# Start-up order and array warm-up in `setup`, ScalarE ordering in the first FFN's streamed opening, and grouping of the final output stores

A Trainium2 kernel in Tile, reviewed for correctness before it was run.

## The reference

~~~python
import jax, jax.numpy as jnp
from jax import lax
import numpy as np
D_MODEL = 1024
BATCH = 1
SEQ = 512
DEPTH = 2
CHUNK = 64
Q_BLOCK = 128
RMS_EPS = 1e-6
D_FF = 2816
POOL_WINDOWS = (2, 4, 8, 16)
POOL_GROUP = D_MODEL // 8
POOL_WIDTH = POOL_GROUP * len(POOL_WINDOWS)
FOX_HEADS = 8
FOX_HEAD_DIM = D_MODEL // (2 * FOX_HEADS)
FOX_WIDTH = FOX_HEADS * FOX_HEAD_DIM
AB_IN = POOL_WIDTH + 3 * FOX_WIDTH + FOX_HEADS
AB_MIX = POOL_WIDTH + FOX_WIDTH
MLA_HEADS = 16
MLA_NOPE = 64
MLA_ROPE = 32
MLA_V = 64
MLA_Q_LORA = 256
MLA_KV_LORA = 128
MLA_IN = MLA_Q_LORA + MLA_KV_LORA + MLA_ROPE
ROPE_THETA = 10000.0
N_EVEN = (DEPTH + 1) // 2
N_ODD = DEPTH // 2
kernel_name = 'hybrid_pool_fox_mla_macaron_encoder'
def rms_norm(x, g):
    xf = x.astype(jnp.float32)
    y = xf * lax.rsqrt(jnp.mean(xf * xf, axis=-1, keepdims=True) + RMS_EPS)
    return (y * g.astype(jnp.float32)).astype(x.dtype)
def swiglu(x, w_gate, w_up, w_down):
    return (jax.nn.silu(x @ w_gate) * (x @ w_up)) @ w_down
def rope_tables(positions):
    inv_freq = ROPE_THETA ** (-jnp.arange(0, MLA_ROPE, 2, dtype=jnp.float32) / MLA_ROPE)
    ang = positions.astype(jnp.float32)[..., None] * inv_freq
    return jnp.cos(ang), jnp.sin(ang)
def apply_rope(x, cos, sin):
    xf = x.astype(jnp.float32)
    half = xf.shape[-1] // 2
    x1, x2 = xf[..., :half], xf[..., half:]
    return jnp.concatenate([x1 * cos - x2 * sin, x2 * cos + x1 * sin], axis=-1).astype(x.dtype)
def blocked_attention(q, k, v, scale, chunk, log_decay=None):
    b, s, h, dk = q.shape
    dv = v.shape[-1]
    nb = s // Q_BLOCK
    q = q * scale
    qb = q.reshape(b, nb, Q_BLOCK, h, dk).transpose(1, 0, 2, 3, 4)
    k_chunk = jnp.arange(s) // chunk
    xs = (qb, jnp.arange(nb))
    if log_decay is not None:
        fk = log_decay.transpose(0, 2, 1)
        fqb = log_decay.reshape(b, nb, Q_BLOCK, h).transpose(1, 0, 3, 2)
        xs = xs + (fqb,)
    def attend(args):
        q_blk, blk = args[0], args[1]
        logits = jnp.einsum('bqhd,bkhd->bhqk', q_blk, k).astype(jnp.float32)
        if log_decay is not None:
            logits = logits + (args[2][..., None] - fk[:, :, None, :])
        t_pos = blk * Q_BLOCK + jnp.arange(Q_BLOCK)
        allowed = k_chunk[None, :] <= (t_pos // chunk)[:, None]
        logits = jnp.where(allowed, logits, -jnp.inf)
        p = jax.nn.softmax(logits, axis=-1)
        return jnp.einsum('bhqk,bkhd->bqhd', p.astype(v.dtype), v)
    out = lax.map(attend, xs)
    return out.transpose(1, 0, 2, 3, 4).reshape(b, s, h, dv)
def pool_mixer(u, w_pool, pool_scale):
    s = u.shape[1]
    cs = jnp.cumsum(u.astype(jnp.float32), axis=1)
    t_count = jnp.arange(s) + 1
    outs = []
    for g, w in enumerate(POOL_WINDOWS):
        lo, hi = g * POOL_GROUP, (g + 1) * POOL_GROUP
        cs_g = cs[..., lo:hi]
        lagged = jnp.pad(cs_g, ((0, 0), (w, 0), (0, 0)))[:, :s]
        count = jnp.minimum(t_count, w).astype(jnp.float32)[None, :, None]
        diff = (cs_g - lagged) / count - u[..., lo:hi].astype(jnp.float32)
        outs.append(diff.astype(u.dtype) @ w_pool[g])
    return jnp.concatenate(outs, axis=-1) * pool_scale
def pool_fox_mixer(h, w_in, b_forget, w_pool, pool_scale, w_out):
    b, s, _ = h.shape
    proj = h @ w_in
    o1 = POOL_WIDTH
    o2 = o1 + FOX_WIDTH
    o3 = o2 + FOX_WIDTH
    o4 = o3 + FOX_WIDTH
    u = proj[..., :o1]
    q = proj[..., o1:o2].reshape(b, s, FOX_HEADS, FOX_HEAD_DIM)
    k = proj[..., o2:o3].reshape(b, s, FOX_HEADS, FOX_HEAD_DIM)
    v = proj[..., o3:o4].reshape(b, s, FOX_HEADS, FOX_HEAD_DIM)
    f_logit = proj[..., o4:] + b_forget
    y_pool = pool_mixer(u, w_pool, pool_scale)
    log_f = jax.nn.log_sigmoid(f_logit.astype(jnp.float32))
    cum_log_f = jnp.cumsum(log_f, axis=1)
    y_fox = blocked_attention(q, k, v, FOX_HEAD_DIM ** -0.5, 1, cum_log_f)
    y = jnp.concatenate([y_pool, y_fox.reshape(b, s, FOX_WIDTH)], axis=-1)
    return y @ w_out
def mla_mixer(h, cos, sin, w_in, q_norm, kv_norm, w_q_b, w_kv_b, w_out):
    b, s, _ = h.shape
    proj = h @ w_in
    c_q = proj[..., :MLA_Q_LORA]
    c_kv = proj[..., MLA_Q_LORA:MLA_Q_LORA + MLA_KV_LORA]
    k_rope = apply_rope(proj[..., MLA_Q_LORA + MLA_KV_LORA:], cos, sin)
    q = (rms_norm(c_q, q_norm) @ w_q_b).reshape(b, s, MLA_HEADS, MLA_NOPE + MLA_ROPE)
    q_rope = apply_rope(q[..., MLA_NOPE:], cos[:, :, None, :], sin[:, :, None, :])
    qk = jnp.concatenate([q[..., :MLA_NOPE], q_rope], axis=-1)
    kv = (rms_norm(c_kv, kv_norm) @ w_kv_b).reshape(b, s, MLA_HEADS, MLA_NOPE + MLA_V)
    k = jnp.concatenate(
        [kv[..., :MLA_NOPE], jnp.broadcast_to(k_rope[:, :, None, :], (b, s, MLA_HEADS, MLA_ROPE))],
        axis=-1)
    v = kv[..., MLA_NOPE:]
    y = blocked_attention(qk, k, v, (MLA_NOPE + MLA_ROPE) ** -0.5, CHUNK)
    return y.reshape(b, s, MLA_HEADS * MLA_V) @ w_out
def setup_inputs(seed: int = 0) -> dict:
    key = jax.random.key(seed)
    ks = jax.random.split(key, 20)
    def normal(k, shape, scale):
        return scale * jax.random.normal(k, shape, jnp.float32)
    x = normal(ks[0], (BATCH, SEQ, D_MODEL), 1.0)
    start = jax.random.randint(ks[1], (BATCH, 1), 0, 64, dtype=jnp.int32) * CHUNK
    positions = (start + jnp.arange(SEQ, dtype=jnp.int32)[None, :]).astype(jnp.int32)
    norm_ffn = 1.0 + normal(ks[2], (DEPTH, 2, D_MODEL), 0.05)
    norm_mix = 1.0 + normal(ks[3], (DEPTH, D_MODEL), 0.05)
    norm_final = 1.0 + normal(ks[4], (D_MODEL,), 0.05)
    ffn_w_gate = normal(ks[5], (DEPTH, 2, D_MODEL, D_FF), D_MODEL ** -0.5)
    ffn_w_up = normal(ks[6], (DEPTH, 2, D_MODEL, D_FF), D_MODEL ** -0.5)
    ffn_w_down = normal(ks[7], (DEPTH, 2, D_FF, D_MODEL), D_FF ** -0.5)
    ab_w_in = normal(ks[8], (N_EVEN, D_MODEL, AB_IN), D_MODEL ** -0.5)
    ab_b_forget = jax.random.uniform(ks[9], (N_EVEN, FOX_HEADS), jnp.float32, 1.0, 6.0)
    pool_w = normal(ks[10], (N_EVEN, len(POOL_WINDOWS), POOL_GROUP, POOL_GROUP), POOL_GROUP ** -0.5)
    pool_scale = 1.0 + normal(ks[11], (N_EVEN, POOL_WIDTH), 0.1)
    ab_w_out = normal(ks[12], (N_EVEN, AB_MIX, D_MODEL), AB_MIX ** -0.5)
    mla_w_in = normal(ks[13], (N_ODD, D_MODEL, MLA_IN), D_MODEL ** -0.5)
    mla_q_norm = 1.0 + normal(ks[14], (N_ODD, MLA_Q_LORA), 0.05)
    mla_kv_norm = 1.0 + normal(ks[15], (N_ODD, MLA_KV_LORA), 0.05)
    mla_w_q_b = normal(ks[16], (N_ODD, MLA_Q_LORA, MLA_HEADS * (MLA_NOPE + MLA_ROPE)), MLA_Q_LORA ** -0.5)
    mla_w_kv_b = normal(ks[17], (N_ODD, MLA_KV_LORA, MLA_HEADS * (MLA_NOPE + MLA_V)), MLA_KV_LORA ** -0.5)
    mla_w_out = normal(ks[18], (N_ODD, MLA_HEADS * MLA_V, D_MODEL), (MLA_HEADS * MLA_V) ** -0.5)
    return {'x': x, 'positions': positions, 'norm_ffn': norm_ffn, 'norm_mix': norm_mix,
            'norm_final': norm_final, 'ffn_w_gate': ffn_w_gate, 'ffn_w_up': ffn_w_up,
            'ffn_w_down': ffn_w_down, 'ab_w_in': ab_w_in, 'ab_b_forget': ab_b_forget,
            'pool_w': pool_w, 'pool_scale': pool_scale, 'ab_w_out': ab_w_out,
            'mla_w_in': mla_w_in, 'mla_q_norm': mla_q_norm, 'mla_kv_norm': mla_kv_norm,
            'mla_w_q_b': mla_w_q_b, 'mla_w_kv_b': mla_w_kv_b, 'mla_w_out': mla_w_out}
def reference(x, positions, norm_ffn, norm_mix, norm_final, ffn_w_gate, ffn_w_up, ffn_w_down,
              ab_w_in, ab_b_forget, pool_w, pool_scale, ab_w_out,
              mla_w_in, mla_q_norm, mla_kv_norm, mla_w_q_b, mla_w_kv_b, mla_w_out):
    cos, sin = rope_tables(positions)
    h = x
    for layer in range(DEPTH):
        h = h + 0.5 * swiglu(rms_norm(h, norm_ffn[layer, 0]), ffn_w_gate[layer, 0],
                             ffn_w_up[layer, 0], ffn_w_down[layer, 0])
        hn = rms_norm(h, norm_mix[layer])
        i = layer // 2
        if layer % 2 == 0:
            h = h + pool_fox_mixer(hn, ab_w_in[i], ab_b_forget[i], pool_w[i], pool_scale[i], ab_w_out[i])
        else:
            h = h + mla_mixer(hn, cos, sin, mla_w_in[i], mla_q_norm[i], mla_kv_norm[i],
                              mla_w_q_b[i], mla_w_kv_b[i], mla_w_out[i])
        h = h + 0.5 * swiglu(rms_norm(h, norm_ffn[layer, 1]), ffn_w_gate[layer, 1],
                             ffn_w_up[layer, 1], ffn_w_down[layer, 1])
    return rms_norm(h, norm_final)
_drawn_inputs = setup_inputs
def setup_inputs(seed=0):
    import zlib
    import numpy as np
    out = dict(_drawn_inputs(seed))
    spreads = {}
    factors = {'mla_q_norm': 8.0, 'mla_kv_norm': 6.9}
    for name, (base, spread) in spreads.items():
        noise = np.random.default_rng([zlib.crc32(name.encode()), seed]).standard_normal(out[name].shape)
        drawn = base * np.exp(spread * noise) if base else spread * noise
        out[name] = __import__('jax').numpy.asarray(drawn.astype(out[name].dtype))
    for name, factor in factors.items():
        out[name] = (out[name] * factor).astype(out[name].dtype)
    return out
~~~

## The kernel before

This version passed the check below.

Parts that the change does not touch are left out, as marked.

~~~python
import math
from contextlib import ExitStack, contextmanager
from itertools import cycle
import concourse.bass as bass
import concourse.tile as tile
from concourse import bass_utils, mybir
from concourse._compat import with_exitstack
from concourse.masks import make_identity
F32 = mybir.dt.float32
F32R = mybir.dt.float32r
I32 = mybir.dt.int32
BF16 = mybir.dt.bfloat16
AF = mybir.ActivationFunctionType
ALU = mybir.AluOpType
AX = mybir.AxisListType
P = 128
S = 512
D = 1024
KC = D // P
TB = S // P
FF = 2816
NF = FF // P
N_FFN = 4
WINDOWS = (2, 4, 8, 16)
FOX_HEADS = 8
MLA_HEADS = 16
FOX_SCALE = 64 ** -0.5
MLA_SCALE = 96 ** -0.5
EPS = 1e-6
MASKED = 1e38
C_FFN = 0
C_MIX = 32
C_FIN = 48
C_QN = 56
C_KVN = 58
C_PS = 59
C_BF = 63
C_INV = 95
C_SGN = 96
N_PAR = 97
ROUND = 1.5 * 2.0 ** 23
TWO_PI = (
# ... lines 43 to 50 left out
K_ORDER = (0, 2, 4, 6, 1, 3, 5, 7)
H = S // 2
SOON = 400
MLA_GROUPS = ((0, 2), (2, 4), (4, 8))
EARLY = 1
GROUPS = ((0,), (1, 2), (3, 4), (5, 6), (7, 8), (9, 10))
SCORE_AT = ((1, 384), (2, 0), (1, 0), (0, 0))
PT_AT = ((0, 0), (1, 0), (2, 0), (1, 384))
PT_COLS = (512, 512, 256)
PAIR_CHUNKS = {6: ("q", 1), 7: ("k", 1), 9: ("q", 2), 10: ("k", 2), 12: ("q", 3), 13: ("k", 3)}
POOL_CHUNKS = {8: 0, 11: 1, 14: 2, 15: 3}
AB_ROWS = ((4, 5, 0, 1), (6, 2, 3, 7))
BETWEEN = ((6, 7), (8,), (9, 10), (11,), (12, 13), (14,), (), (15,))
HALVES = (slice(0, 64), slice(64, P))
def side_by_side(tile):
    v = tile.rearrange("p s n -> p (s n)")[:, 0:S].rearrange("p (q s c) -> p q s c", s=4, c=64)
    return v[:, :, ::3, :], v[:, :, 1:3, :]
BANKS = dict(px=2, py=1, pz=2, pa=2, pc=1)
MIXER_BANKS = dict(pa=("pa", "pa", "pc"), pb=("pz", "pz", "py"), pc=("px",))
class Trunk:
    def __init__(self, ctx, tc, d, out):
# ... lines 72 to 77 left out
        self.dram = ctx.enter_context(
            tc.tile_pool(name="dram", bufs=2, space=bass.MemoryType.DRAM)
        )
        self.state = ctx.enter_context(tc.tile_pool(name="state", bufs=1))
        self.psum = ctx.enter_context(
            tc.tile_pool(name="psum", bufs=1, space=bass.MemoryType.PSUM)
        )
        self.wpool = ctx.enter_context(tc.tile_pool(name="weights", bufs=4))
# ... lines 86 to 93 left out
        self.rstdB = self.keep([P, S], F32, "rstdB")
        self.par = self.keep([P, N_PAR], F32, "par")
    @contextmanager
    def behind(self):
        with ExitStack() as stack:
            for ins in self.last:
                stack.enter_context(self.tc.issue_after(ins.ins))
            yield
    def soon(self):
        return self.tc.high_priority(SOON)
    def keep(self, shape, dt, name):
        return self.state.tile(shape, dt, name=name, tag=name)
# ... lines 106 to 108 left out
    def bank(self, tag):
        tag = next(self.tags[tag])
        return self.psum.tile([P, S], F32, name=self.name(tag), tag=tag, bufs=BANKS[tag])
    def banks(self, **tags):
        self.tags = {tag: cycle(t) for tag, t in tags.items()}
    def ring(self, tag, bufs, shape=(P, S)):
        return self.state.tile(list(shape), F32, name=self.name(tag), tag=tag, bufs=bufs)
    def temp(self, dt=F32, tag="t", bufs=4, shape=(P, S)):
        if tag == "t" and not self.temps:
            return self.ring("sq", 2)
        return self.pool.tile(
            list(shape), dt, name=self.name(tag), tag=tag, bufs=self.temps if tag == "t" else bufs
        )
    def hi(self, out, in_, scale=1.0):
        return self.nc.scalar.activation(out, in_, AF.Copy, scale=scale)
    def lo(self, out, in_, hi, scale=None):
        nc = self.nc
        if scale is None:
            return nc.vector.tensor_tensor(out, in_, hi.bitcast(F32), op=ALU.subtract)
        else:
            return nc.vector.scalar_tensor_tensor(
                out, in_, scale, hi.bitcast(F32), op0=ALU.mult, op1=ALU.subtract
            )
    def pe(self, ins):
        if self.ordered:
            self.tc.keep_in_program_order(ins)
    def mm3(self, out, ah, al, bh, bl, start, stop, **kw):
        mm = self.nc.tensor.matmul
        self.pe(mm(out, ah, bh, start=start, stop=False, **kw))
        mm(out, ah, bl, start=False, stop=False, **kw)
        mm(out, al, bh, start=False, stop=stop, **kw)
    def rawtile(self):
        return self.wpool.tile([P, 8, P], F32, name=self.name("raw"), tag="raw", bufs=3)
    def load(self, src, piece=8, blocks=8):
        raw = self.rawtile()
        for b0 in range(0, blocks, piece):
            b1 = min(b0 + piece, blocks)
            self.nc.sync.dma_start(
                raw[:, b0:b1, :].rearrange("p b m -> p (b m)"), src[:, b0 * P : b1 * P]
            )
        return raw
    def wtile(self, tag):
        return self.wpool.tile([P, 8, P], F32R, name=self.name(tag), tag=tag)
    def split(self, raw, piece=8, blocks=8, pool=False):
        nc = self.nc
        wh, wl = self.wtile("wh"), self.wtile("wl")
        for b0 in range(0, blocks, piece):
            r, h, l = (
                x[:, b0 : min(b0 + piece, blocks), :].rearrange("p b m -> p (b m)")
                for x in (raw, wh, wl)
            )
            if pool:
                self.hi(h, r)
                n = h.shape[1]
                for c in range(0, n, S):
                    cs = slice(c, min(c + S, n))
                    nc.gpsimd.tensor_tensor(
                        l[:, cs], r[:, cs], h[:, cs].bitcast(F32), op=ALU.subtract
                    )
            else:
                self.hi(h, r)
                self.lo(l, r, h)
        return wh, wl
    def unit(self, src, blocks=8, piece=8, pool=False):
        return self.split(self.load(src, piece, blocks), piece, blocks, pool)
    def setup(self):
        nc, d = self.nc, self.d
        k = self.keep
        self.warm = k([P, 1], F32, "warm")
        nc.gpsimd.memset(self.warm, 0.0)
        nc.scalar.activation(self.warm, self.warm, AF.Sqrt)
        nc.sync.dma_start(self.par, d["par"])
        self.ident = k([P, P], F32, "ident")
        make_identity(nc, self.ident)
        self.eps = k([P, 2], F32, "eps")
        nc.gpsimd.memset(self.eps[:, 0:1], EPS)
        nc.gpsimd.memset(self.eps[:, 1:2], 4.0 * EPS)
        self.ones = k([P, P], F32, "ones")
        nc.gpsimd.memset(self.ones, 1.0)
        self.ident_b = k([P, P], BF16, "ident_b")
        nc.vector.tensor_copy(self.ident_b, self.ident)
        self.ones_r = k([P, P], F32R, "ones_r")
        nc.vector.tensor_copy(self.ones_r, self.ones)
    def setup_tables(self):
        nc, d, k = self.nc, self.d, self.keep
        t = self.temp()
        nc.gpsimd.affine_select(
            out=t[:, :P], in_=self.ones, pattern=[[1, P]], compare_op=ALU.is_ge, fill=0.0,
            base=0, channel_multiplier=-1,
        )
        self.tri = k([P, P], F32R, "tri")
        nc.vector.tensor_copy(self.tri, t[:, :P])
        t = self.temp()
        nc.vector.tensor_scalar(t[:, :P], self.tri.bitcast(F32), MASKED, None, op0=ALU.mult)
        c = self.temp()
        nc.vector.scalar_tensor_tensor(
            c[:, :P], self.ident, -MASKED, t[:, :P], op0=ALU.mult, op1=ALU.add
        )
        self.causal = k([P, 2 * P], BF16, "causal")
        for n in range(2):
            nc.vector.tensor_copy(self.causal[:, n * P : (n + 1) * P], c[:, :P])
        self.sel8 = k([P, FOX_HEADS], F32, "sel8")
        nc.vector.tensor_tensor(
            self.sel8, self.ident[:, 0:8], self.ident[:, 32:40], op=ALU.add
        )
        for c in (64, 96):
            nc.vector.tensor_tensor(
                self.sel8, self.sel8, self.ident[:, c : c + 8], op=ALU.add
            )
        self.part = k([P, 16], F32, "part")
        nc.gpsimd.iota(
            self.part, pattern=[[1, 16]], base=1, channel_multiplier=0,
            allow_small_or_imprecise_dtypes=True,
        )
        nc.vector.reciprocal(self.part, self.part)
        self.f = k([P, KC, FOX_HEADS], F32, "f")
        nc.sync.dma_start(self.f.rearrange("p c m -> p (c m)"), d["w_f"])
    def rope_tables(self):
        nc, r = self.nc, self.rope
        vec = nc.vector
        n, nh = self.ring("sq", 2), self.ring("sq", 2)
        nc.sync.dma_start(r.bitcast(I32), self.d["positions"])
        steps = [
            lambda: nc.gpsimd.memset(self.chunked, 0.0),
            lambda: nc.gpsimd.memset(self.chunked[0:64, :, 64:P], MASKED),
            lambda: vec.tensor_copy(r, r.bitcast(I32)),
            lambda: vec.tensor_scalar(
                r, r, self.par[:, C_INV : C_INV + 1], None, op0=ALU.mult
            ),
        ]
# ... lines 239 to 256 left out
        ts(r, r, PI32, -PI32, ALU.min, ALU.max)
        sign = self.par[:, C_SGN : C_SGN + 1]
        def angles():
            for q in range(4):
                rows = slice(32 * q, 32 * q + 32)
                if q in (0, 3):
# ... lines 263 to 265 left out
                    )
                else:
                    vec.tensor_scalar(r[rows, :], r[rows, :], sign[rows, :], None, op0=ALU.mult)
        steps.append(angles)
        steps.append(lambda: nc.scalar.activation(r, r, AF.Sin))
        return steps
    def square_into(self, src, first, last=False, part=slice(0, S), by=None):
        nc, acc = self.nc, self.acc[:, part]
        if first:
            nc.scalar.activation(acc, src, AF.Square)
            self.squares = [acc]
        else:
            sq = self.ring("sq", 2)[:, part]
            ins = nc.scalar.activation(sq, src, AF.Square)
            if last:
                self.last.append(ins)
            if last and part != slice(0, S):
                self.squares.append(sq)
            else:
                by = by or (nc.vector if last else nc.gpsimd)
                by.tensor_tensor(acc, acc, sq, op=ALU.add)
    def prep(self, c, col):
        g = self.par[:, col + c : col + c + 1]
        self.hi(self.xh[c], self.h[c], scale=g)
        return self.lo(self.xl[c], self.h[c], self.xh[c], scale=g)
    def stats(self, n, rstdB, then=None):
        return self.sums(n, then)(rstdB)
    def table(self, func, after):
        with self.tc.issue_after(after.ins):
            self.nc.scalar.activation(self.warm, self.warm, func)
    def sums(self, n, then=None, above=None):
# ... lines 297 to 299 left out
        for i, sq in enumerate(self.squares):
            for t in range(blocks):
                self.pe(nc.tensor.matmul(ps[:, t : t + 1], sq[:, t * P : (t + 1) * P],
                                         self.ones[:, 0:1], start=i == 0 and t == 0,
                                         stop=i == n_sq - 1, skip_group_check=True))
        ms, root, rr, rt = (
# ... lines 306 to 308 left out
        if above is None:
# ... lines 310 to 314 left out
            if then is not None:
                self.table(then, squared)
        else:
            nc.vector.scalar_tensor_tensor(
                ms, ps[:, 0:blocks], 1.0 / n, above, op0=ALU.mult, op1=ALU.add
# ... lines 320 to 328 left out
        def spread(rstdB):
            pb = self.bank("pc")[:, 0 : blocks * P]
            for t in range(blocks):
                self.pe(nc.tensor.matmul(
                    pb[:, t * P : (t + 1) * P], rt[:, t : t + 1].to_broadcast([P, P]),
                    self.ident, start=True, stop=True,
# ... lines 335 to 345 left out
    def ffn(self, f, col, next_col, start=False, rope=False):
        nc, d = self.nc, self.d
        with self.tc.tile_pool(name=self.name("ffn"), bufs=1) as pool:
            self.banks(**{tag: (tag,) for tag in BANKS})
            def tile_(tag, bufs, shape, dt=F32):
                return pool.tile(list(shape), dt, name=self.name(tag), tag=tag, bufs=bufs)
# ... lines 352 to 354 left out
            down = []
            steps = self.rope_tables() if rope else []
            def fill():
                if steps and self.mark:
                    with self.tc.issue_after(self.mark.ins):
                        steps.pop(0)()
                if down:
# ... lines 362 to 365 left out
            def unit(s, blocks=8):
# ... lines 367 to 369 left out
                elif self.turn:
                    wh, wl = self.wtile("wh"), self.wtile("wl")
                else:
                    wh, wl = (tile_(tag, 2, (P, 8, P), F32R) for tag in ("vh", "vl"))
                self.hi(flat(wh), flat(s))
# ... lines 375 to 395 left out
            def rights(n):
                xs = ((self.xh, self.xl), (self.eh, self.el))
                out = []
                for p in range(4):
                    if n < 4:
                        c, t = 2 * p + n // 2, n % 2
                        out.append([x[c][:, t * H : (t + 1) * H] for x in xs[0]])
                    else:
                        out.append([x[p][:, n - 4, :] for x in xs[1]])
                return out
            b11, t1, b21, b22, t2, t3, t4 = (rights(n) for n in range(7))
            def seven(left, t, ahead):
# ... lines 408 to 411 left out
                )
                px, py, pz = self.bank("px"), self.bank("py"), self.bank("pz")
                x, y, z = (b[:, 0:H] for b in (px, py, pz))
                product(px, wa, 0, b11, True, False)
                with self.soon():
                    act(c11, x, AF.Copy)
                product(py, wa, 4, b21, True, True)
                with self.soon():
                    tt(c11, c11, y, op=ALU.add)
# ... lines 421 to 423 left out
                    act(c22, z, AF.Copy)
                product(px, ws, 4, t2, False, False)
                with self.soon():
                    act(c21, x, AF.Copy)
                tt(c11, c11, rB[:, 0:H], op=ALU.mult)
                if self.held:
                    self.held -= 1
                else:
                    fill()
                product(pz, wb, 4, t4, False, True)
                with self.soon():
                    tt(c21, c21, z, op=ALU.add)
                product(px, wb, 0, t1, False, False)
                with self.soon():
                    tt(c22, c22, x, op=ALU.add)
                tt(t[:, 1, :], t[:, 1, :], rB, op=ALU.mult)
                fill()
                product(px, wr, 0, b22, False, True)
                with self.soon():
                    tt(c12, x, rB[:, H:S], op=ALU.mult)
            def eight(run, t, tags, each=lambda: None):
                for m in range(2):
                    ps = self.project(*self.unit(run[m]), K_ORDER, tag=tags[m])
                    with self.soon():
                        nc.vector.tensor_tensor(t[:, m, :], ps, rB, op=ALU.mult)
                    each()
            def begin():
                raws = [self.rawtile() for _ in range(3)] + [tile_("s", 1, (P, 8, P))]
                ws = [(self.wtile("wh"), self.wtile("wl")) for _ in raws]
                banks = [self.bank(tag) for tag in ("pa", "px", "pa", "pz")]
                runs = d["w_gu"][f, 0:2].rearrange("m i p n -> p (m i) n")
                for b, c in enumerate(K_ORDER):
                    k, r0 = b // 2, b % 2 * 4
                    nc.sync.dma_start(self.h[c], d["x"][:, c, :])
                    nc.sync.dma_start(
                        raws[k][:, r0 : r0 + 4, :], runs[:, :, b * P : (b + 1) * P]
                    )
                    self.prep(c, col)
                    x, h, l = (flat(y[:, r0 : r0 + 4, :]) for y in (raws[k], *ws[k]))
                    self.hi(h, x)
                    self.lo(l, x, h)
                    for r in range(4):
                        wh, wl = (y[:, r0 + r, :] for y in ws[k])
                        self.mm3(banks[r], wh, wl, self.xh[c], self.xl[c], b == 0, b == KC - 1)
                    if b:
                        self.square_into(self.h[K_ORDER[b - 1]], b == 1, by=nc.vector)
                self.square_into(self.h[c], False, True)
                self.settle()
                return banks
            def right_factors():
                late = []
                for p in range(4):
                    x, t = (tile_(tag, 4, (P, 2, S), F32R).bitcast(F32) for tag in ("hh", "hl"))
                    for m in range(2):
                        c = 2 * p + m
                        self.hi(x[:, m, :], self.h[c], scale=self.par[:, col + c : col + c + 1])
                    x11, x12, x21, x22 = (x[:, m, i : i + H] for m in range(2) for i in (0, H))
                    t = t.rearrange("p a (b n) -> p (a b) n", b=2)
                    if p % 2 == 0:
                        d1 = flat(tile_("sh", 2, (P, 4, P), F32R).bitcast(F32))
                    d = d1[:, p % 2 * H : (p % 2 + 1) * H]
                    tt = nc.vector.tensor_tensor
                    tt(d, x12, x11, op=ALU.subtract)
                    tt(t[:, 0, :], x22, d, op=ALU.subtract)
                    tt(t[:, 1, :], x22, x12, op=ALU.subtract)
                    tt(t[:, 2, :], x21, t[:, 0, :], op=ALU.subtract)
                    with ExitStack() as stack:
                        if start:
                            stack.enter_context(self.tc.issue_after(self.root.ins))
                        self.hi(self.eh[p], t[:, 0:3, :])
                    self.lo(self.el[p], t[:, 0:3, :], self.eh[p])
                    late.append((t1[p], d))
                def finish():
                    for (th, tl), t in late:
                        self.hi(th, t)
                        self.lo(tl, t, th)
                return finish
            runs = iter(range(NF))
            def downs(hid, keep=False):
                n = 2 * len(hid)
                ws = {}
                def chunk(c, part=slice(0, S)):
                    r, b = c * n // 8, c * n % 8
                    if r not in ws:
                        ws[r] = unit(self.load(d["w_dn"][f, next(runs)]))
# ... lines 509 to 521 left out
                return [lambda c=c: chunk(c) for c in range(KC)]
            plain = 2 if start else 1
            quads = [(n, i) for n in range(plain, NF // 2) for i in range(2)]
            def run(n, i):
# ... lines 526 to 531 left out
            for group in GROUPS:
                hid = []
                self.held = 2 if group is GROUPS[-1] else 0
                for n in group:
                    gu = []
                    for i in range(2):
# ... lines 538 to 541 left out
                        elif n:
                            with self.tc.issue_after(self.root.ins):
                                eight(run(n, i), t, ("px", "pz"), fill)
                        elif start:
# ... lines 546 to 552 left out
                            if i == 0:
                                with self.behind():
                                    finish = right_factors()
                        else:
                            eight(run(n, i), t, (("pa", "pa"), ("px", "pz"))[i])
                            if i == 0:
# ... lines 559 to 563 left out
                    if n == plain - 1:
                        with ExitStack() as stack:
                            if start:
                                stack.enter_context(self.tc.issue_after(out.ins))
                            ahead()
                    g, u = gu
                    made = nc.vector.tensor_tensor(u, u, g, op=ALU.mult)
                    hh, hl = tile_("hh", 4, (P, 2, S), F32R), tile_("hl", 4, (P, 2, S), F32R)
                    hidden = self.hi(hh, u)
                    self.lo(hl, u, hh)
                    hid.append((hh, hl))
                    if start and n == 1:
                        with self.tc.issue_after(made.ins):
                            self.setup_tables()
                    if n == plain - 1:
                        finish()
                if group is not GROUPS[-1]:
                    while down:
                        fill()
                    down = downs(hid)
            self.table(AF.Sqrt, hidden)
            while down:
                fill()
            if next_col == C_FIN:
                self.finish(downs(hid, True))
                return
            down = downs(hid)
            for c in range(KC):
                fill()
                self.next(c, next_col)
            self.pending = True
    def finish(self, down):
        nc = self.nc
        for n in range(2):
            part = slice(n * H, (n + 1) * H)
            for c in range(KC):
                down[c](part)
                h = self.h[c][:, part]
                with self.soon():
                    self.square_into(h, c == 0, c == KC - 1, part)
                    self.hi(h, h, scale=self.par[:, C_FIN + c : C_FIN + c + 1])
            with self.soon():
                r = self.rstdB[:, part]
                pb = self.stats(D, r)
                for cs in ((0, 1, 2), (6, 7), (3, 4, 5)):
                    for c in cs:
                        h = self.h[c][:, part]
                        if c > 5:
                            nc.gpsimd.tensor_tensor(h, h, r, op=ALU.mult)
                        else:
                            nc.vector.tensor_tensor(h, h, pb, op=ALU.mult)
                    cs = slice(cs[0], cs[-1] + 1)
                    nc.sync.dma_start(self.out[:, cs, part], self.hs[:, cs, part])
    def next(self, c, col):
        with self.soon():
            self.last = [self.prep(c, col)]
            self.square_into(self.h[c], c == 0, c == KC - 1)
    def project(self, wh, wl, order=tuple(range(KC)), at=None, then=None, tag="pa"):
        ps = self.bank(tag)
        for b, k in enumerate(order):
            if b == at:
                then()
            self.mm3(ps, wh[:, b, :], wl[:, b, :], self.xh[k], self.xl[k],
                     b == 0, b == KC - 1)
        self.settle()
        return ps
    def out_project(self, src, yh, yl, next_col, order=tuple(range(KC))):
        for c in range(KC):
            wh, wl = self.unit(src[c])
            ps = self.bank("pa")
            for k in order:
                self.mm3(ps, wh[:, k, :], wl[:, k, :], yh[k], yl[k],
                         k == order[0], k == order[-1])
            with self.soon():
                self.nc.vector.tensor_tensor(self.h[c], ps, self.h[c], op=ALU.add)
            self.next(c, next_col)
        self.pending = True
    def part_project(self, src, yh, yl):
        n = len(yh)
        ws = {}
        def block(b):
            r = b // 8
            if r not in ws:
                ws[r] = self.unit(src[r], pool=True)
# ... lines 648 to 655 left out
    def scores(self, block, mask):
        banks = [self.bank("pb") for _ in range(3)]
        out = [None] * TB
        for i in (3, 2, 0, 1):
# ... lines 660 to 662 left out
            if i != 2:
                c1 = c0 + P * (i + 1)
                n = P if i else 2 * P
                self.pe(self.nc.tensor.matmul(
                    banks[bank][:, c1 - n : c1], self.ident_b, mask[:, :n],
                    start=False, stop=True, skip_group_check=True,
                ))
        return out
    def probabilities(self, pool, sc, e, last):
        nc = self.nc
        def small(tag, n=1):
            return pool.tile([P, n, TB], F32, name=self.name(tag), tag=tag, bufs=3)
# ... lines 675 to 678 left out
        pr = [pool.tile([P, S], F32, name=self.name("pr"), tag="pr", bufs=4) for _ in range(3)]
        for i in (3, 2, 0, 1):
            bank, ps, cs = sc[i]
            nc.vector.tensor_reduce(mn[:, i : i + 1], ps[:, cs], op=ALU.min, axis=AX.X)
        for i in (3, 2, 0, 1):
            bank, ps, cs = sc[i]
            self.exp = nc.scalar.activation(
                pr[bank][:, cs], ps[:, cs], AF.Exp, bias=mn[:, i : i + 1],
                scale=-1.0, accum_out=sm[:, i : i + 1],
            )
        if e and last:
            self.over.append(self.sums_of.pop(0))
        elif e:
            sm = self.sums_of.pop(0)
            over = pool.tile([P, 32], F32, name=self.name("over"), tag="over", bufs=2)
            turned = pool.tile([P, 32], F32, name=self.name("turned"), tag="turned", bufs=2)
# ... lines 695 to 697 left out
            row = self.dram.tile([2, S], F32, name=self.name("row"), tag="row", bufs=2)
            for b in range(4):
                nc.sync.dma_start(
                    row.rearrange("e (t b c) -> b (e t) c", b=4, c=32)[b],
                    turned[32 * b : 32 * b + 8, :],
                )
            for n, rows in enumerate(HALVES):
                nc.sync.dma_start(self.acc[rows, :], row[n, :].partition_broadcast(64))
            self.over.append(None)
        return pr
    def divided(self, y):
# ... lines 709 to 715 left out
        for t in range(TB):
            for e, rows in enumerate(HALVES):
                self.pe(nc.tensor.matmul(
                    ps[rows, t * P : (t + 1) * P], sm[:, e, t : t + 1].to_broadcast([P, 64]),
                    self.ident, start=True, stop=True,
                ))
        nc.vector.tensor_tensor(y, y, ps, op=ALU.mult)
    def transposed(self, pool, pr):
# ... lines 724 to 731 left out
        for bank in range(3):
            ps = self.bank("pc")
            for c0, sb, s0 in blocks[bank]:
                self.pe(nc.tensor.transpose(
                    ps[:, c0 : c0 + P], pr[sb][:, s0 : s0 + P], self.ident
                ))
            n = PT_COLS[bank]
            th = pool.tile([P, S], F32R, name=self.name("th"), tag="th", bufs=3)
            tl = pool.tile([P, S], F32R, name=self.name("tl"), tag="tl", bufs=3)
# ... lines 741 to 744 left out
    def weighted(self, pt, v, y, e):
        nc = self.nc
        ps = self.bank("pa")
        for j in range(TB):
            bank, c0 = PT_AT[j]
            cs = slice(c0, c0 + (TB - j) * P)
            for part in pt[bank]:
                self.pe(nc.tensor.matmul(ps[:, j * P :], v(j), part[:, cs],
                                         start=j == 0 and part is pt[bank][0],
                                         stop=j == TB - 1 and part is pt[bank][1]))
# ... lines 755 to 757 left out
    def forget(self, k2):
        nc = self.nc
        NFH = TB * FOX_HEADS
        wf = []
        for e in self.eh[0:2]:
            t = e[:, 2, :].rearrange("p (c m) -> p c m", m=64)
            nc.gpsimd.memset(t.bitcast(F32), 0.0)
            f = self.f[:, len(wf) : len(wf) + 4, :]
            self.hi(t[:, :, 0:8], f)
# ... lines 767 to 769 left out
        for k in range(KC):
            for x in (self.xh, self.xl):
                nc.tensor.matmul(pf[0:64, :], wf[k], x[k],
                                 start=k == 0 and x is self.xh, stop=k == KC - 1 and x is self.xl)
        f = self.temp()
        nc.vector.tensor_tensor(f[0:64, :], pf[0:64, :], self.rstdB[0:64, :], op=ALU.mult)
        pf = self.bank("pc")
        for t in range(TB):
            nc.tensor.matmul(pf[:, t * 8 : t * 8 + 8], f[0:64, t * P : (t + 1) * P],
                             self.sel8[0:64, :], start=True, stop=True)
        tag = dict(tag="f", bufs=6, shape=(P, NFH))
        x = self.temp(**tag)
        nc.vector.tensor_tensor(x, pf[:, :NFH], self.par[:, C_BF : C_BF + NFH], op=ALU.add)
        a = self.temp(**tag)
        nc.scalar.activation(a, x, AF.Abs)
# ... lines 785 to 800 left out
        ll = self.temp(F32R, tag="nl", bufs=1)
        nc.gpsimd.memset(lh.bitcast(F32), 0.0)
        nc.gpsimd.memset(ll.bitcast(F32), 0.0)
        for t in range(TB):
            self.hi(lh[:, t * P : t * P + 8], x[:, t * 8 : t * 8 + 8])
            self.lo(ll[:, t * P : t * P + 8], x[:, t * 8 : t * 8 + 8], lh[:, t * P : t * P + 8])
        pf = self.bank("pc")
        for i in range(TB):
            o = pf[:, i * P : (i + 1) * P]
            for t in range(i + 1):
                m = self.tri if t == i else self.ones_r
                nc.tensor.matmul(o, lh[:, t * P : (t + 1) * P], m, start=t == 0, stop=False)
                nc.tensor.matmul(o, ll[:, t * P : (t + 1) * P], m, start=False, stop=t == i)
        for e in (1, 0):
            nf = k2[e][HALVES[1 - e], :]
            if e:
                nc.gpsimd.memset(nf.bitcast(F32), 0.0)
                self.hi(nf[0:8, :], pf[0:8, :], scale=1.0)
                self.lo(nf[32:40, :], pf[0:8, :], nf[0:8, :], scale=1.0)
            else:
                nc.vector.tensor_copy(nf, k2[1][HALVES[0], :].bitcast(F32))
    def pool_fox(self, next_col):
        nc, d = self.nc, self.d
        with self.tc.tile_pool(name=self.name("fox"), bufs=1) as pool:
            self.banks(**MIXER_BANKS)
            self.pool, self.temps, self.then = pool, 3, AF.Sigmoid
            def ptile(tag, bufs=1, dt=F32R, shape=(P, S)):
                return pool.tile(list(shape), dt, name=self.name(tag), tag=tag, bufs=bufs)
# ... lines 829 to 855 left out
            def operands(head):
# ... lines 857 to 862 left out
                nc.scalar.activation(
                    q2[b, :].rearrange("p (t n) -> p t n", n=P),
                    self.ones[b, None, :].to_broadcast([64, TB, P]),
                    AF.Copy, scale=self.sel8[b, head : head + 1],
                )
# ... lines 868 to 877 left out
            def head_scores(head, q1, q2, k1, k2):
                def block(o, i, start):
                    qs = slice(i * P, (i + 1) * P)
                    ks = slice(0, (i + 1) * P)
                    nc.tensor.matmul(o, q1[:, qs], k1[:, ks], start=start, stop=False,
                                     skip_group_check=True)
                    nc.tensor.matmul(o, q2[:, qs], k2[:, ks], start=False, stop=False,
                                     skip_group_check=True)
                return self.probabilities(pool, self.scores(block, self.causal), head % 2,
# ... lines 887 to 912 left out
            for head in range(FOX_HEADS):
# ... lines 914 to 921 left out
                for n in BETWEEN[head]:
                    if n in PAIR_CHUNKS:
                        which, pair = PAIR_CHUNKS[n]
                        if which == "q":
                            tq[pair] = project_pair(n, -FOX_SCALE)
                        else:
                            tk[pair] = project_pair(n, 1.0)
                    else:
                        later.append(pooling(POOL_CHUNKS[n], chunk(n)))
                if done is not None:
# ... lines 932 to 943 left out
    def pooling(self, pool, yh, yl):
        nc, d = self.nc, self.d
        raw = self.wpool.tile([P, 8, P], F32, name=self.name("raw"), tag="raw", bufs=3)
        wp = raw[:, 0:4, :].rearrange("p b m -> p (b m)")
        nc.sync.dma_start(wp, d["w_pool"])
        wph = self.temp(F32R, tag="nh", bufs=1)
        wpl = self.temp(F32R, tag="nl", bufs=1)
        self.hi(wph, wp)
        self.lo(wpl, wp, wph)
        def group(g, ps):
# ... lines 954 to 957 left out
            while lag < win:
                s = self.temp()
                nc.gpsimd.tensor_tensor(s[:, lag:], cur[:, lag:], cur[:, : S - lag], op=ALU.add)
                nc.gpsimd.tensor_copy(s[:, :lag], cur[:, :lag])
                cur, lag = s, lag * 2
            dif = self.temp()
# ... lines 964 to 977 left out
            def finish():
                po = self.bank("pa")
                gs = slice(g * P, (g + 1) * P)
                for n, part in enumerate(parts):
                    self.mm3(po[:, n * H : (n + 1) * H], wph[:, gs], wpl[:, gs], *part, True, True)
                sc = self.par[:, C_PS + g : C_PS + g + 1]
                self.hi(yh[g], po, scale=sc)
                self.lo(yl[g], po, yh[g], scale=sc)
            return finish
        return group
    def mla(self, next_col):
        nc, d = self.nc, self.d
        wm = d["w_mla"]
        with self.tc.tile_pool(name=self.name("mla"), bufs=1) as pool:
            self.banks(**MIXER_BANKS)
            self.pool, self.temps = pool, 3
            def ptile(tag, bufs=1, dt=F32R, shape=(P, S)):
                return pool.tile(list(shape), dt, name=self.name(tag), tag=tag, bufs=bufs)
# ... lines 996 to 999 left out
            def parts(n, t, gcol):
                ch, cl = ptile(f"ch{n}"), ptile(f"cl{n}")
                g = self.par[:, gcol : gcol + 1]
                self.hi(ch, t, scale=g)
                self.lo(cl, t, ch, scale=g)
# ... lines 1005 to 1068 left out
            def qkv_unit(pair):
                both = pair % 2 == 0
                cols = slice(0, 7 * P) if both else slice(7 * P, 12 * P)
                units[pair] = self.unit(
                    d["w_qkv"][pair // 2][:, cols], 5 + 2 * both, pool=pair > 0
# ... lines 1074 to 1113 left out
            def query(head):
# ... lines 1115 to 1122 left out
                self.hi(qh, tq)
                nc.gpsimd.tensor_tensor(ql, tq, qh.bitcast(F32), op=ALU.subtract)
            def head_scores(head):
                qh, ql = queries[head % 4]
# ... lines 1127 to 1187 left out
def kernel_body(ctx: ExitStack, tc: tile.TileContext, d, out):
# ... lines 1189 to 1193 left out
    with tc.tile_pool(name="rope", bufs=1) as pool:
        k.rope = pool.tile([P, S], F32, name="rope")
        k.chunked = pool.tile([P, 2, P], BF16, name="chunked")
# ... lines 1197 to 1199 left out
_NAMES = ("x", "positions", "par", "w_gu", "w_dn", "w_ab", "w_f", "w_pool", "w_mla", "w_qkv")
def _lay_out(i):
# ... lines 1202 to 1272 left out
    o["par"] = np.concatenate([
        cols(i["norm_ffn"]), cols(i["norm_mix"]), cols(i["norm_final"]),
        cols(i["mla_q_norm"]), cols(i["mla_kv_norm"]), cols(i["pool_scale"]),
        np.broadcast_to(np.tile(i["ab_b_forget"][0], TB), (P, TB * FOX_HEADS)),
# ... lines 1277 to 1279 left out
def kernel(**inputs):
# ... lines 1281 to 1287 left out
    for name, a in _lay_out(inputs).items():
        arrays[f"in_{name}_dram"] = a
        aps[name] = nc.dram_tensor(
            f"in_{name}_dram", a.shape, _mybir.dt.from_np(a.dtype), kind="ExternalInput"
        ).ap()
    out = nc.dram_tensor("out_0_dram", (P, KC, S), F32, kind="ExternalOutput").ap()
# ... lines 1294 to 1299 left out
~~~

## The change

The change shortens the kernel's two ends. At the start, the parameter load moves to the ScalarE DMA queue so that the sync queue can begin on `x` and the weights, and thirteen throwaway fp32 matmuls keep TensorE active while the first data arrives. In `begin`, each square for the norm statistics is queued behind the next weight split on ScalarE, so the split that feeds the matmuls goes first. At the end, the second half's first output chunk is stored alone, so that its DMA starts sooner.

~~~diff
--- before.py
+++ after.py
@@ -173,19 +173,22 @@
         return self.split(self.load(src, piece, blocks), piece, blocks, pool)
     def setup(self):
         nc, d = self.nc, self.d
         k = self.keep
+        nc.scalar.dma_start(self.par, d["par"])
         self.warm = k([P, 1], F32, "warm")
         nc.gpsimd.memset(self.warm, 0.0)
         nc.scalar.activation(self.warm, self.warm, AF.Sqrt)
-        nc.sync.dma_start(self.par, d["par"])
+        self.ones = k([P, P], F32, "ones")
+        nc.gpsimd.memset(self.ones, 1.0)
+        ps = self.psum.tile([P, S], F32, name="busy", tag="py", bufs=BANKS["py"])
+        for _ in range(13):
+            nc.tensor.matmul(ps[:, 0:P], self.ones, self.ones, start=True, stop=True)
         self.ident = k([P, P], F32, "ident")
         make_identity(nc, self.ident)
         self.eps = k([P, 2], F32, "eps")
         nc.gpsimd.memset(self.eps[:, 0:1], EPS)
         nc.gpsimd.memset(self.eps[:, 1:2], 4.0 * EPS)
-        self.ones = k([P, P], F32, "ones")
-        nc.gpsimd.memset(self.ones, 1.0)
         self.ident_b = k([P, P], BF16, "ident_b")
         nc.vector.tensor_copy(self.ident_b, self.ident)
         self.ones_r = k([P, P], F32R, "ones_r")
         nc.vector.tensor_copy(self.ones_r, self.ones)
@@ -459,15 +462,16 @@
                         raws[k][:, r0 : r0 + 4, :], runs[:, :, b * P : (b + 1) * P]
                     )
                     self.prep(c, col)
                     x, h, l = (flat(y[:, r0 : r0 + 4, :]) for y in (raws[k], *ws[k]))
-                    self.hi(h, x)
+                    split = self.hi(h, x)
                     self.lo(l, x, h)
                     for r in range(4):
                         wh, wl = (y[:, r0 + r, :] for y in ws[k])
                         self.mm3(banks[r], wh, wl, self.xh[c], self.xl[c], b == 0, b == KC - 1)
                     if b:
-                        self.square_into(self.h[K_ORDER[b - 1]], b == 1, by=nc.vector)
+                        with self.tc.issue_after(split.ins):
+                            self.square_into(self.h[K_ORDER[b - 1]], b == 1, by=nc.vector)
                 self.square_into(self.h[c], False, True)
                 self.settle()
                 return banks
             def right_factors():
@@ -604,9 +608,9 @@
                     self.hi(h, h, scale=self.par[:, C_FIN + c : C_FIN + c + 1])
             with self.soon():
                 r = self.rstdB[:, part]
                 pb = self.stats(D, r)
-                for cs in ((0, 1, 2), (6, 7), (3, 4, 5)):
+                for cs in ((0,), (1, 2), (6, 7), (3, 4, 5)) if n else ((0, 1, 2), (6, 7), (3, 4, 5)):
                     for c in cs:
                         h = self.h[c][:, part]
                         if c > 5:
                             nc.gpsimd.tensor_tensor(h, h, r, op=ALU.mult)
~~~

## The check

The check is the build for the chip, then a run in the instruction-level simulator with its race detector on. The run must end, and the outputs must be finite and agree with the reference within bounds. The ways it can end:

A. it passes
B. a data race: two accesses to the same memory (SBUF, PSUM or DRAM) that nothing orders, a PSUM bank conflict among them
C. a semaphore race: a wait that different increments can meet, or an increment or clear that is not ordered with a wait and can change what the wait sees
D. deadlock or hang: instructions wait on each other for ever, whether the build finds the cycle, the simulator stops, or the run times out
E. NaN or inf turns up in an output or on the way
F. wrong values: finite, but they differ from the reference by more than the check allows
G. a read of memory that was never written or still holds another tile's data, or an access out of bounds
H. the build refuses the kernel: no space, an operand or instruction that the hardware rules do not allow, or a check of the builder such as low-precision accumulation
I. the chip stops the program with an error

## The review, before the run

**Warm-up matmuls.**
- `ps = self.psum.tile([P, S], F32, name="busy", tag="py", bufs=BANKS["py"])` takes the only `py` slot. The tag, shape and `bufs` match those `bank` uses, so the PSUM total stays 2+1+2+2+1 = 8 banks.
- Writers are thirteen TensorE matmuls and there is no reader. They overwrite one another on one in-order engine.
- Each has `start=True, stop=True`, so no accumulation group stays open.
- The opening in `begin` uses `("pa", "px", "pa", "pz")` and never `py`. The next visible user is `seven`, whose `product(py, wa, 4, b21, True, True)` passes True for start. It waits only for the release of `busy`, which depends on the thirteen matmuls alone, so no slot cycle can form.
- Leftover data or written bits in columns 0–127 do no harm. Per the Trainium skill's PSUM page, a starting matmul clears the bits of its whole bank over the quadrants it writes.
- The operand `self.ones` is now allocated and memset before the loop. Its later uses, `ones_r` and the tables, still follow. fp32 operands are already used with `self.ones[:, 0:1]` in `sums`.
- `self.psum` exists from the constructor. The direct `tile` call avoids `self.tags`, which only `self.banks(...)` fills.

**Parameter load.**
- `nc.scalar.dma_start(self.par, d["par"])` writes a tile made by `self.keep` in the constructor. It has no predecessor to wait on.
- All visible readers (`prep`, `right_factors`, the rope steps, `forget`, `pooling`, `parts` in `mla`, `finish`) come later in the trace and get a tracked dependency on the DMA.
- It is a plain fp32 copy with no cast or transpose, which ScalarE's hardware descriptor path allows.
- This is the only ScalarE DMA in the visible code. Its completion semaphore is generated, not written by hand.

**Ordering edge in `begin`.**
- `split = self.hi(h, x)` returns the ScalarE activation, so `split.ins` is the kind of object that `issue_after` takes elsewhere.
- For b = 1..7, the edge puts the Square of chunk b−1 after the split of chunk b. The accumulator add is on VectorE and gets no edge.
- A cycle would need a split to depend on an earlier square. The split needs only its raw piece and a `wh` slot.
- The raw buffers are three `raw` plus one `s`, and the four `wh`/`wl` pairs fit `bufs=4`. All are taken before the loop.
- `sq` has two slots. Each is released by a VectorE add that waits only on its own Square and `acc`; neither can block a split.
- The final `square_into(self.h[c], False, True)` is outside the block and still appends to `self.last`, which `behind` uses.
- The edge orders issue only; data dependencies on `acc` and `sq` are still tracked.

**Final stores.**
- `for cs in (...) if n else (...)` is valid Python: the conditional expression selects the tuple.
- For n = 1 the groups cover 0, 1–2, 6–7 and 3–5, which is each chunk exactly once. For n = 0 the old tuple stands.
- `(0,)` becomes `slice(0, 1)`, giving [128, 1, 256] on both sides. The output regions are disjoint.
- The test `c > 5` still sends only 6 and 7 to GpSimd. That path reads `r` in SBUF, never `pb` in PSUM.

**Numerics.** No arithmetic on live data changes. The accumulation order of squares into `acc` is the same.

**Least trusted place.** The warm-up tile deserves the least trust: it is written thirteen times and never read, so it rests on the builder accepting an unread PSUM tile. The mixed DMA queues come next. Nothing shown gives either a concrete failing path.

Chances: A 92%, B 1.5%, C 1.5%, D 2%, E 0.5%, F 0.5%, G 0.5%, H 1%, I 0.5%.

Forecast: A

## The result

The version passed the check. It also gave the right result on a Trainium2 chip.

## Which parts matter

Each of these was run through the same check:

- the change without its part at lines 177 to 177 (from `self.warm = k([P, 1], F32, "warm")`) of the kernel before: was refused by the build ("  line 1297, in kernel: with _tile.TileContext(nc, schedule_with_timeline_sim=True) as tc:")
- the change without its part at lines 186 to 187 (from `self.ones = k([P, P], F32, "ones")`) of the kernel before: passed the check

## Why

**The parameter load.**
- The change adds `nc.scalar.dma_start(self.par, d["par"])` and removes `nc.sync.dma_start(self.par, d["par"])`. After it, the ScalarE load is the only visible writer of `par`.
- The tile is made once in the constructor, and every visible reader (`prep`, `right_factors`, the rope steps, `forget`, `pooling`, `parts` in `mla`, `finish`) is traced later. The generated dependency therefore orders each read behind the DMA, whichever engine issues it.
- One run bears on this. With the part at line 177 left out, the new load is absent while the old one is still removed, and the build refused the kernel at `with _tile.TileContext(nc, schedule_with_timeline_sim=True) as tc:`.
- That fits a tile that is read but never loaded. The printed message gives no reason, so this reading is an inference.

**The warm-up operand.**
- The loop `nc.tensor.matmul(ps[:, 0:P], self.ones, self.ones, start=True, stop=True)` stands after `nc.gpsimd.memset(self.ones, 1.0)`, so TensorE's reads wait on GpSimd's write.
- A loop placed before the allocation would have found no `self.ones` in the visible code (not run).
- Removing the later pair is not needed for correctness. With the part at lines 186 to 187 left out, `ones` is made twice under one tag, and the check still passed.
- That is consistent with the second tile taking the slot after the warm-up matmuls release the first, and with all later code reading the second.

**The warm-up bank.**
- `tag="py", bufs=BANKS["py"]` reuses an existing one-slot tag, so the PSUM total stays 2+1+2+2+1 = 8 banks. A new tag would have asked for a ninth (not run).
- The thirteen matmuls run on one in-order engine, each opens and closes its own group, and nothing reads the result.
- `begin` uses `("pa", "px", "pa", "pz")` and so does not wait on `py`.
- `seven` writes its bank with `product(py, wa, 4, b21, True, True)`. In the visible code, its first call needs for that slot only the release of `busy`, which depends on those matmuls alone.

**The ordering edge in `begin`.**
- In code order within a trip, `split = self.hi(h, x)` comes first and the `square_into` under `issue_after(split.ins)` comes after. The edge points from an earlier ScalarE instruction to a later one.
- As data, the split needs its raw piece and a `wh` slot and no square's result, so no cycle closes.
- `sq` has two slots. Trip b = 1 writes `acc` directly and trips 2 to 7 use `sq`, so trip 4 is the first to reuse a slot. It waits for trip 2's VectorE add, which needs only its own square and `acc`.

**The final stores.**
- With `n` equal to 1, the groups `((0,), (1, 2), (6, 7), (3, 4, 5))` name each of the eight chunks once. The slice runs from `cs[0]` to `cs[-1] + 1`, which makes `(0,)` one chunk wide.
- A dropped chunk would have left part of `out` unwritten (not run).

**Not settled.** No run leaves out the busy matmuls, the `issue_after` edge or the store grouping alone. No timing is shown, so whether the change makes the kernel faster is open.

## On a chip

This version gave the right result on a Trainium2 chip, so for this kernel the chip run agrees with the simulator pass. Neither result shows whether the thirteen matmuls release the clock gate in time: the Trainium skill's TensorE page says that depends on a free-running activity window, and nothing shown measures it.

## The review in hindsight

The forecast of A was right. What decided it was closing each suspicion at its own line: `busy` reuses the `py` slot with no reader, `self.ones` is written before the loop, the edge runs from split to later square, and the four store groups cover every chunk once.

The place marked as least trusted, an unread PSUM tile, was accepted by the build.

One step was loose. The review says of the raw and weight buffers "All are taken before the loop." The `tile()` calls are there, but a tile gets its slot at its first write, which for set `k = b // 2` falls in trips 0, 2, 4 and 6. The conclusion stands, because three `raw` tiles fit `bufs=3`, one `s` tile has its own slot, and four weight pairs fit four slots.

The review also did not say that the added and the removed `par` loads must go together, which is the part that the refused build touches.

## What to carry to other kernels

When a load moves to another queue, check that exactly one load of the tile remains and that it stands before every reader; here the change without its new load of `par` was refused by the build. For throwaway warm-up matmuls, check that the operand is written first, that the bank reuses an existing tag within the eight PSUM banks, and that the next user of that tag opens with a starting matmul. For an added issue-order edge, confirm that it points from an earlier instruction to a later one on which the earlier does not depend.
